# A change to a kernel

A Trainium2 kernel in Tile for eight cores. Each change is traced through the code before it is run; then its result is given, and at the end why.

## The inputs

From the reference program:

~~~python
D_MODEL = 1024
BATCH = 1
SEQ = 1024
DEPTH = 2
GRID_W = 64
CTX_LEN = 256
N_MIXERS = 4
MIX_CONV = 0
MIX_POOL = 1
MIX_MLA = 2
MIX_CHUNK = 3
BRANCH = D_MODEL
EPS = 1e-6
CONV_WIDTH = 31
POOL_WINDOWS = (2, 4, 8, 16)
POOL_GROUP = BRANCH // len(POOL_WINDOWS)
MLA_HEADS = D_MODEL // 128
MLA_NOPE = 128
MLA_ROPE = 64
MLA_V = 128
MLA_Q_RANK = 3 * D_MODEL // 8
MLA_KV_RANK = D_MODEL // 4
MLA_KVC = MLA_KV_RANK + MLA_ROPE
MLA_SCALE = (MLA_NOPE + MLA_ROPE) ** -0.5
ROPE_THETA = 10000.0
Q_BLOCK = 128
CHUNK = 128
CHUNK_GROUPS = 8
CHUNK_GC = BRANCH // CHUNK_GROUPS
kernel_name = 'hybrid_interleaved_diffusion_block'
_drawn_inputs = setup_float32
def setup_float32(seed: int = 0) -> dict:
    key = jax.random.key(0)
    ks = iter(jax.random.split(key, 40))
    def nrm(shape, s):
        return jax.random.normal(next(ks), shape, jnp.float32) * s
    nA, nB, nC, nD = (_n_layers_of(k) for k in range(N_MIXERS))
    D, E = D_MODEL, BRANCH
    HQK = MLA_HEADS * (MLA_NOPE + MLA_ROPE)
    HKV = MLA_HEADS * (MLA_NOPE + MLA_V)
    HV = MLA_HEADS * MLA_V
    return {
        'x': nrm((BATCH, SEQ, D), 1.0),
        'c': nrm((BATCH, D), 1.0),
        'ctx': nrm((BATCH, CTX_LEN, D), 1.0),
        'c_ctx': nrm((D,), 1.0),
        'norm_g': 1.0 + nrm((DEPTH, D), 0.05),
        'w_mod': nrm((DEPTH, D, 3 * D), 0.5 * D ** -0.5),
        'b_mod': nrm((DEPTH, 3 * D), 0.01),
        'cv_w_in': nrm((nA, D, 3 * E), D ** -0.5),
        'cv_dw': nrm((nA, CONV_WIDTH, E), CONV_WIDTH ** -0.5),
        'cv_db': nrm((nA, E), 0.01),
        'cv_ln_g': 1.0 + nrm((nA, E), 0.05),
        'cv_ln_b': nrm((nA, E), 0.01),
        'cv_w_out': nrm((nA, E, D), E ** -0.5),
        'pl_w_in': nrm((nB, D, 2 * E), D ** -0.5),
        'pl_w_grp': nrm((nB, len(POOL_WINDOWS), POOL_GROUP, POOL_GROUP), POOL_GROUP ** -0.5),
        'pl_scale': 1.0 + nrm((nB, E), 0.05),
        'pl_w_out': nrm((nB, E, D), E ** -0.5),
        'ml_w_in': nrm((nC, D, MLA_KVC + MLA_Q_RANK + HV), D ** -0.5),
        'ml_q_norm': 1.0 + nrm((nC, MLA_Q_RANK), 0.05),
        'ml_kv_norm': 1.0 + nrm((nC, MLA_KV_RANK), 0.05),
        'ml_w_uq': nrm((nC, MLA_Q_RANK, HQK), MLA_Q_RANK ** -0.5),
        'ml_w_ukv': nrm((nC, MLA_KV_RANK, HKV), MLA_KV_RANK ** -0.5),
        'ml_nope_norm': 1.0 + nrm((nC, 2, MLA_NOPE), 0.05),
        'ml_rope_norm': 1.0 + nrm((nC, 2, MLA_ROPE), 0.05),
        'ml_w_out': nrm((nC, HV, D), HV ** -0.5),
        'ch_w_in': nrm((nD, D, 3 * E), D ** -0.5),
        'ch_ln_g': 1.0 + nrm((nD, E), 0.05),
        'ch_ln_b': nrm((nD, E), 0.01),
        'ch_w_s': nrm((nD, CHUNK_GROUPS, CHUNK, CHUNK), CHUNK ** -0.5),
        'ch_b_s': 1.0 + nrm((nD, CHUNK, CHUNK_GROUPS), 0.05),
        'ch_w_out': nrm((nD, E, D), E ** -0.5),
    }
def setup_float32(seed=0):
    import zlib
    import numpy as np
    out = dict(_drawn_inputs(seed))
    spreads = {}
    factors = {'norm_g': 3.738,
     'b_mod': 6.801,
     'cv_db': 8.0,
     'cv_ln_g': 8.0,
     'cv_ln_b': 33.185,
     'pl_scale': 6.262}
    for name, (base, spread) in spreads.items():
        noise = np.random.default_rng([zlib.crc32(name.encode()), seed]).standard_normal(out[name].shape)
        drawn = base * np.exp(spread * noise) if base else spread * noise
        out[name] = jnp.asarray(drawn.astype(out[name].dtype))
    for name, factor in factors.items():
        out[name] = (out[name] * factor).astype(out[name].dtype)
    return out
def setup_inputs():
    return {k: jnp.asarray(v).astype(jnp.bfloat16) for k, v in setup_float32(0).items()}
~~~

## The kernel

This version passes the check below.

~~~python
import numpy as np
import ml_dtypes
import concourse.bass as bass
from concourse import mybir
from concourse.libnrt import PhysicalAddress, get_dma_mask_from_physical, logical_to_physical_core_id
BF = mybir.dt.bfloat16
F32 = mybir.dt.float32
ACT = mybir.ActivationFunctionType
ALU = mybir.AluOpType
AX = ("core_a", "core_b", "hbm")
EPS = 1e-6
P = 128
H = 144
def input_shard_spec():
    return {
        "x": (None, AX, None),
        "w_mod": (None, None, AX),
        "b_mod": (None, AX),
        "cv_dw": (None, None, AX),
        "cv_db": (None, AX),
    }
def _consts():
    bf = ml_dtypes.bfloat16
    cm = np.zeros((P, 256), np.float32)
    cm[:, :P] = np.eye(P)
    cm[np.arange(P), P + np.arange(P) % 32] = 1
    L = 1024
    tab = np.zeros((8, P, 544), np.float32)
    for core in range(8):
        t = core * P + np.arange(P)
        for g in range(4):
            h = 1 << g
            tab[core, :, g * P:(g + 1) * P] = 1.0 / (np.minimum(t + h, L) - np.maximum(t - h, 0))
        for w in range(2):
            i = core * P - 8 + 16 * w + np.arange(P)
            tab[core, :, 512 + w] = (i >= 0) & (i < L)
        for i in range(8):
            if core > 0:
                tab[core, (core - 1) * 16 + 8 + i, 514 + i] = 1
            if core < 7:
                tab[core, (core + 1) * 16 + i, 522 + i] = 1
    return cm.astype(bf), tab.reshape(8 * P, 544).astype(bf)
def kernel(tc, ins, outs):
    nc = tc.nc
    out = outs[0]
    cm_np, tab_np = _consts()
    cm_d = nc.inline_tensor(cm_np, name="cmask")
    tab_d = nc.inline_tensor(tab_np, name="ctab")
    G8 = [list(range(8))]
    V, S, T, PL = nc.vector, nc.scalar, nc.tensor, nc.gpsimd
    dma = nc.sync.dma_start
    dma2 = nc.scalar.dma_start
    pools = [tc.tile_pool(name="sb", bufs=1), tc.tile_pool(name="ps", bufs=8, space=bass.MemoryType.PSUM)]
    sb, pp = [p.__enter__() for p in pools]
    def st(shape, dt=BF, name=None, tag=None):
        return sb.tile(shape, dt, name=name, tag=tag or name)
    def ps(dt=F32, name="psb"):
        return pp.tile([P, 512 if dt == F32 else 1024], dt, name=name, tag="ps")
    def after(a, b, sync=False):
        cls = mybir.DependencyClass.Sync if sync else mybir.DependencyClass.NoSync
        tc.add_manual_dep(a.ins, b.ins.name, mybir.DependencyInfo(cls, mybir.DependencyReason.DATA), reason="order")
        return a
    vra = st([30, P], BF, "vra")
    cm = st([P, 256], BF, "cm")
    xo = st([P, 1024], BF, "xo")
    wm = [st([P, 8, 384], BF, f"wm{i}") for i in range(2)]
    wmr = [ins["w_mod"][i].rearrange("(k p) n -> p k n", p=P) for i in range(2)]
    dma(out=xo[:], in_=ins["x"][0])
    dma(out=cm[:], in_=cm_d[:, :])
    dma(out=wm[0][:], in_=wmr[0])
    ident = cm[:, 0:P]
    mask = cm[:, P:P + 32]
    ones = st([P, P], BF, "ones")
    V.memset(ones[:], 1.0)
    onesf = st([P, P], F32, "onesf")
    PL.memset(onesf[:], 1.0)
    nhalf = st([P, 2], F32, "nhalf")
    V.memset(nhalf[:], -0.5)
    warm = st([P, 1], BF, "warm")
    S.activation(warm[:], ones[:, 0:1], ACT.Silu)
    dma2(out=vra[0:8, :], in_=ins["c"][0].rearrange("(k p) -> k p", p=P))
    dma2(out=vra[8:24, :], in_=ins["norm_g"][:, :].rearrange("a (k p) -> (a k) p", p=P))
    dma2(out=vra[24:30, :], in_=ins["b_mod"][:, :].rearrange("a (m p) -> (a m) p", p=P))
    xe = st([16, 1024], BF, "xe")
    pid = nc.sync.partition_id()
    w0 = st([P, 8, 3, P], BF, "w0")
    wi = ins["cv_w_in"][0].rearrange("(k p) n -> p k n", p=P)
    def load_w0(j):
        return dma(out=w0[:, :, j, :], in_=wi[:, :, bass.ds(pid * P + j * 1024, P)])
    load_w0(1)
    dma(out=xe[0:8, :], in_=ins["x"][0, 0:8, :])
    dma(out=xe[8:16, :], in_=ins["x"][0, 120:128, :])
    vrb = st([32, P], BF, "vrb")
    PL.memset(vrb[:], 0.0)
    dwr = st([31, P], BF, "dwr")
    dma(out=dwr[:], in_=ins["cv_dw"][0])
    dma(out=vrb[0:8, :], in_=ins["cv_ln_g"][0].rearrange("(k p) -> k p", p=P))
    dma(out=vrb[8:16, :], in_=ins["cv_ln_b"][0].rearrange("(k p) -> k p", p=P))
    dma(out=vrb[24:25, :], in_=ins["cv_db"][:, :])
    marks = st([P, 16], BF, "marks")
    nmark = [0]
    def mark():
        n = nmark[0]
        nmark[0] += 1
        return after(PL.memset(marks[0:1, n:n + 1], 0.0), cc.last_trigger)
    xg = [st([P, 8, 2, P], BF, f"xg{i}") for i in range(4)]
    modg = [st([P, 8, 3], F32, f"modg{i}") for i in range(2)]
    edg = st([P, 1024], BF, "edg")
    sgr = st([P, 8, H], BF, "sgr")
    yrx = st([P, 8, H + 4], BF, "yrx")
    V.memset(yrx[:], 1.0)
    yr = yrx[:, :, 2:H + 2]
    shared = xg + modg + [edg, sgr, yrx]
    ctx = tc.collective(replica_groups=G8, shared_outs=[t[:] for t in shared], sems=len(shared) + 4)
    cc = ctx.__enter__()
    sem = {id(t): s for t, s in zip(shared, cc.sems)}
    fsem = cc.sems[len(shared):]
    def gather(dst, src, pat):
        inc = cc.remote_dma_broadcast_einops(dst[:], src, remote_sem=sem[id(dst)], repeat=pat)
        cc.wait_inc(sem[id(dst)], inc, acquire=[dst[:]])
        return mark()
    def a2a(dst, src_tile):
        src = src_tile[:]
        src = bass.AP(src.tensor, src.offset, [list(src.ap[0]), [P, 8], [1, H]])
        view = dst[:, :, 2:H + 2] if dst is yrx else dst[:]
        inc = cc.remote_dma_broadcast_einops(view, src, remote_sem=sem[id(dst)],
                                             rearrange="R p S f -> S p R f")
        cc.wait_inc(sem[id(dst)], inc, acquire=[dst[:]])
        return mark()
    def spin(n, src, dep=None, w=512):
        pj = ps(F32, "pj")
        for _ in range(n):
            r = T.matmul(pj[:, 0:w], ident, src, start=True, stop=True)
            if dep is not None:
                after(r, dep)
        return r
    ss2 = st([P, 2], F32, "ss2")
    ssx = st([P, 1], F32, "ssx")
    junk = st([P, 512], BF, "junk")
    junk2 = st([P, 512], BF, "junk2")
    S.activation(junk[:], xo[:, 0:512], ACT.Square, accum_out=ss2[:, 0:1])
    V.scalar_tensor_tensor(junk2[:], xo[:, 512:1024], 1.0, xo[:, 512:1024], ALU.mult, ALU.mult, accum_out=ss2[:, 1:2])
    V.tensor_tensor(ssx[:], ss2[:, 0:1], ss2[:, 1:2], ALU.add)
    rx = st([P, 1], F32, "rx")
    V.tensor_scalar(rx[:], ssx[:], 1.0 / 1024, EPS, ALU.mult, ALU.add)
    PL.tensor_tensor(rx[:], rx[:], nhalf[:, 0:1], ALU.pow)
    xh = st([P, 1024], BF, "xh")
    xs = st([P, 8, P], BF, "xs")
    def send_x(i):
        c = slice(256 * i, 256 * i + 256)
        V.tensor_scalar(xh[:, c], xo[:, c], rx[:], None, ALU.mult)
        tp = ps(BF, "tp")
        for j in range(2):
            T.transpose(tp[:, j * P:(j + 1) * P], xh[:, (2 * i + j) * P:(2 * i + j + 1) * P], ident)
        (S.copy if i == 1 else V.tensor_copy)(xs[:, 2 * i:2 * i + 2, :].rearrange("p k f -> p (k f)"), tp[:, 0:256])
        return gather(xg[i], xs[:, 2 * i:2 * i + 2, :], "R p k f -> S p R k f")
    cp0 = send_x(0)
    tv = ps(BF, "tv")
    T.transpose(tv[:, 0:30], vra[:, :], ident[0:30, 0:30])
    vec = st([P, 30], F32, "vec")
    V.tensor_copy(vec[:], tv[:, 0:30])
    sc_ = st([P, 8], BF, "silc")
    S.activation(sc_[:], vec[:, 0:8], ACT.Silu)
    mods = [st([P, 3], F32, f"mods{i}") for i in range(2)]
    def mod(i, dep=None):
        pm = ps(F32, "pm")
        for m in range(3):
            for k in range(8):
                r = T.matmul(pm[:, m:m + 1], wm[i][:, k, m * P:(m + 1) * P], sc_[:, k:k + 1], start=k == 0, stop=k == 7)
                if dep is not None:
                    after(r, dep)
        V.tensor_tensor(mods[i][:], pm[:, 0:3], vec[:, 24 + 3 * i:27 + 3 * i], ALU.add)
        gather(modg[i], mods[i][:], "R p m -> S p R m")
    def mod_vec(i, dep=None):
        A = st([P, 8], F32, f"A{i}")
        mg = modg[i][:].rearrange("p r m -> p (r m)")
        a = V.scalar_tensor_tensor(A[:], mg[:, 8:16], 1.0, vec[:, 8 + 8 * i:16 + 8 * i], ALU.add, ALU.mult)
        if dep is not None:
            after(a, dep)
        return A, mg[:, 0:8], mg[:, 16:24]
    mod(0)
    A0, sh0, gt0 = mod_vec(0)
    after(load_w0(0), cp0, True)
    send_x(1)
    send_x(2)
    cp3 = send_x(3)
    after(load_w0(2), cp3, True)
    xT = st([P, 8, H], BF, "xT")
    tp = ps(BF, "tp")
    for k in range(8):
        T.transpose(tp[:, k * P:(k + 1) * P], xo[:, k * P:(k + 1) * P], ident)
    S.copy(xT[:, :, 8:136], tp[:, :].rearrange("p (k f) -> p k f", k=8))
    after(dma(out=wm[1][:], in_=wmr[1]), cp3, True)
    tab = st([P, 544], BF, "tab")
    after(dma(out=tab[:], in_=tab_d[bass.ds(pid * P, P), :]), cp3, True)
    val, sel = tab[:, 512:514], tab[:, 514:530]
    wo0 = st([P, 8, 1024], BF, "wo0")
    wo1 = st([P, 8, 1024], BF, "wo1")
    wpl = st([P, 8, 2048], BF, "wpl")
    wgrp = st([P, 4, 2, 256], BF, "wgrp")
    plsb = st([P, 1024], BF, "plsb")
    wo0r = ins["cv_w_out"][0].rearrange("(k p) n -> p k n", p=P)
    wo1r = ins["pl_w_out"][0].rearrange("(k p) n -> p k n", p=P)
    wplr = ins["pl_w_in"][0].rearrange("(k p) n -> p k n", p=P)
    for hh in range(2):
        s4 = slice(4 * hh, 4 * hh + 4)
        after(dma(out=wo0[:, s4, :], in_=wo0r[:, s4, :]), cp3, True)
    after(dma(out=wgrp[:], in_=ins["pl_w_grp"][0].rearrange("g (c p) n -> p g c n", p=P)), cp3, True)
    after(dma(out=plsb[:], in_=ins["pl_scale"][:, :].broadcast_to([P, 1024])), cp3, True)
    sh0b = st([P, 8], BF, "sh0b")
    V.tensor_copy(sh0b[:], sh0)
    w0s = st([P, 3, 8, P], BF, "w0s")
    def scale_w0(j):
        for k in range(8):
            w = V.tensor_scalar(w0s[:, j, k, :], w0[:, k, j, :], A0[:, k:k + 1], None, ALU.mult)
            if j == 2:
                after(w, bacp)
    bias0 = st([P, 3], F32, "bias0")
    scale_w0(1)
    scale_w0(0)
    onw = st([P, 512], BF, "onw")
    PL.memset(onw[:], 1.0)
    pin = [[ps(F32, "pin") for _ in range(2)] for _ in range(2)]
    def inproj(acc, j, h, i, last=True):
        r = None
        for kk in range(2):
            k = 2 * i + kk
            r = T.matmul(acc[:, :], w0s[:, j, k, :], xg[i][:, 4 * h:4 * h + 4, kk, :], start=k == 0, stop=last and k == 7)
        return r
    def inproj_h(h, i):
        inproj(pin[h][1], 1, h, i)
        r = inproj(pin[h][0], 0, h, i, False)
        if i == 3:
            r = T.matmul(pin[h][0][:, :], dba[:], onw[:], start=False, stop=True)
        return r
    pb0 = ps(F32, "pb0")
    def bias_mm(n, j, dep):
        for k in range(8):
            m = T.matmul(pb0[:, n:n + 1], w0[:, k, j, :], sh0b[:, k:k + 1], start=k == 0, stop=k == 7, skip_group_check=True)
            after(m, dep)
        return m
    for h in range(2):
        pinb = inproj(pin[h][1], 1, h, 0)
    tvb = ps(BF, "tvb")
    after(T.transpose(tvb[:, 0:32], vrb[:, :], ident[0:32, 0:32]), pinb)
    pdw = ps(F32, "pdw")
    for p in range(4):
        for j in range(4):
            m = T.matmul(pdw[32 * p:32 * p + 32, 8 * j:8 * j + 8], dwr[:, 32 * j:32 * j + 32], ident[0:31, p:32:4],
                     start=True, stop=True, tile_position=(0, 32 * p), skip_group_check=True)
            after(m, pinb)
    bias_mm(0, 1, pinb)
    spin(1, xo[:, 0:512], m)
    for h in range(2):
        pin0 = inproj(pin[h][0], 0, h, 0)
    bias_mm(2, 0, pin0)
    for i in (1, 2):
        for h in range(2):
            inproj_h(h, i)
    V.tensor_scalar(bias0[:, 0:1], pb0[:, 0:1], 0.5, None, ALU.mult)
    V.tensor_copy(bias0[:, 2:3], pb0[:, 2:3])
    dba = st([P, P], BF, "dba")
    bacp = V.tensor_scalar(dba[:], ident, bias0[:, 2:3], None, ALU.mult)
    vecb = st([P, 32], F32, "vecb")
    V.tensor_copy(vecb[:], tvb[:, 0:32])
    lng, lnb, db = vecb[:, 0:8], vecb[:, 8:16], vecb[:, 24:25]
    dwt = st([P, 4, 8], BF, "dwt")
    S.copy(dwt[:].rearrange("p j q -> p (j q)"), pdw[:, 0:32])
    w4 = st([P, 4, 8, 32], BF, "w4")
    for j in range(4):
        V.tensor_tensor(w4[:, j], dwt[:, j, :].unsqueeze(2).broadcast_to([P, 8, 32]),
                         mask.unsqueeze(1).broadcast_to([P, 8, 32]), ALU.mult)
    for h in range(2):
        lastab = inproj_h(h, 3)
    scale_w0(2)
    bias_mm(1, 2, lastab)
    V.tensor_copy(bias0[:, 1:2], pb0[:, 1:2])
    YW = 1024 + 32
    y4 = st([P, 4, YW], BF, "y4")
    PL.memset(y4[:, :, 0:16], 0.0)
    PL.memset(y4[:, :, 1024:YW], 0.0)
    th = st([P, 1024], BF, "th")
    yg = st([P, 1024], BF, "yg")
    sgp = st([P, 1024 + 16], BF, "sgp")
    ycp = st([P, 1024 + 16], BF, "ycp")
    for t in (sgp, ycp):
        PL.memset(t[:, 0:8], 0.0)
        PL.memset(t[:, 1032:1040], 0.0)
    for h in range(2):
        sl = slice(512 * h, 512 * h + 512)
        S.activation(th[:, sl], pin[h][1][:, :], ACT.Tanh, scale=0.5, bias=bias0[:, 0:1])
        V.scalar_tensor_tensor(yg[:, sl], th[:, sl], 1.0, pin[h][0][:, :], ALU.add, ALU.mult)
    for h in range(2):
        sl = slice(512 * h, 512 * h + 512)
        n = 0
        for p in range(4):
            for j in range(4):
                eng = (V, V, PL, V, V, S, V, V, PL, V, S, V, (V, PL)[h], V, S, PL)[n]
                n += 1
                o, i_ = y4[32 * p:32 * p + 32, j, 15 - p + 512 * h:15 - p + 512 * h + 512], yg[32 * j:32 * j + 32, sl]
                cpy = (S.copy if eng is S else eng.tensor_copy)(o, i_)
                if eng is S:
                    lastcp = cpy
    pgc = {}
    def gmm(h, ks, dep):
        if h not in pgc:
            pgc[h] = ps(F32, "pgc")
        for k in ks:
            m = T.matmul(pgc[h][:, :], w0s[:, 2, k, :], xg[k // 2][:, 4 * h:4 * h + 4, k % 2, :], start=k == 0, stop=k == 7)
            after(m, dep)
        return m
    def gact(h):
        after(S.activation(sgp[:, 8 + 512 * h:520 + 512 * h], pgc[h][:, :], ACT.Silu, bias=bias0[:, 1:2]), lastcp)
    mod(1, lastab)
    gather(edg, xe[:], "R p f -> S (R p) f")
    gmm(0, range(4), lastab)
    for c0, cn in ((0, 480), (480, 272), (752, 272)):
        pc = ps(F32, "pc")
        for q in range(8):
            for j in range(4):
                lastc = T.matmul(pc[32 * j:32 * j + 32, 0:cn], w4[:, j, q, :], y4[:, j, c0 + 4 * q:c0 + 4 * q + cn],
                                 start=q == 0, stop=q == 7, tile_position=(0, 32 * j))
        if c0 == 480:
            yev = V.tensor_scalar(ycp[:, 8 + c0:8 + c0 + cn], pc[:, 0:cn], 0.5, db, ALU.mult, ALU.add)
        else:
            S.activation(ycp[:, 8 + c0:8 + c0 + cn], pc[:, 0:cn], ACT.Identity, scale=0.5, bias=db)
    evm = a2a(yrx, ycp)
    gmm(0, range(4, 8), lastc)
    gact(0)
    gmm(1, range(4), lastc)
    for g in range(4):
        wg = V.tensor_tensor(wgrp[:, g], wgrp[:, g], plsb[:, 256 * g:256 * g + 256].unsqueeze(1).broadcast_to([P, 2, 256]), ALU.mult)
        after(wg, yev)
    idA, idB = ident, cm[:, 112:128]
    def gram(pq, src, k):
        a, b = src[:, k, 0:P], src[:, k, 16:H]
        T.matmul(pq[:, 0:P], a, a, start=k == 0, stop=k == 7, skip_group_check=True)
        return T.matmul(pq[:, P:H], b, src[:, k, P:H], start=False, stop=k == 7, skip_group_check=True)
    def diag_of(pq, dst):
        V.scalar_tensor_tensor(junk[:, 0:P], pq[:, 0:P], 1.0 / 1024, idA, ALU.mult, ALU.mult, accum_out=dst[:, 0:1])
        V.scalar_tensor_tensor(junk[:, P:H], pq[:, P:H], 1.0 / 1024, idB, ALU.mult, ALU.mult, accum_out=dst[:, 1:2])
    def spread(col, dt, name, dep=None, vdep=None):
        d = st([P, H], dt, name)
        v = V.tensor_scalar(d[:, 0:P], idA, col[:, 0:1], None, ALU.mult)
        if vdep is not None:
            after(v, vdep)
        S.activation(d[:, P:H], idB, ACT.Copy, scale=col[:, 1:2])
        pb = ps(F32, "pb")
        r = T.matmul(pb[:, 0:H], (ones if dt == BF else onesf)[:], d[:], start=True, stop=True)
        if dep is not None:
            after(r, dep)
        return pb[:, 0:H], r
    pgr = ps(F32, "pgr")
    for r in range(8):
        T.matmul(pgr[:, 0:P + 1], yrx[:, r, 2:P + 2], yrx[:, r, 1:P + 2], start=r == 0, stop=r == 7, skip_group_check=True)
        lastgr = T.matmul(pgr[:, P + 1:H + 2], yrx[:, r, 18:H + 2], yrx[:, r, P + 2:H + 3], start=False, stop=r == 7,
                          skip_group_check=True)
    gmm(1, range(4, 8), lastgr)
    gact(1)
    evg = a2a(sgr, sgp)
    mu = st([P, 2], F32, "mu")
    m2 = st([P, 2], F32, "m2")
    rs = st([P, 2], F32, "rs")
    V.tensor_scalar(mu[:], pgr[:, 0:H + 2:H + 1], 1.0 / 1024, None, ALU.mult)
    V.scalar_tensor_tensor(m2[:], mu[:], 1.0, mu[:], ALU.mult, ALU.mult)
    diag_of(pgr[:, 1:H + 1], rs)
    V.tensor_scalar(m2[:], m2[:], EPS, None, ALU.subtract)
    for w in range(2):
        eps = V.tensor_scalar(rs[:, w:w + 1], rs[:, w:w + 1], m2[:, w:w + 1], EPS, ALU.subtract, ALU.max)
    PL.tensor_tensor(rs[:], rs[:], nhalf[:], ALU.pow)
    pmu, pbm = spread(mu, BF, "dmu", None, eps)
    mub = st([P, H], BF, "mub")
    S.copy(mub[:], pmu)
    spin(4, w0s[:, 0, 0:4, :], pbm)
    prs, pbr = spread(rs, BF, "drs")
    rsb = st([P, H], BF, "rsb")
    rsc = V.tensor_copy(rsb[:], prs)
    ph = ps(F32, "ph")
    for k in range(8):
        m = T.matmul(ph[:, 16 * k:16 * k + 16], edg[:, k * P:(k + 1) * P], sel, start=True, stop=True)
        after(m, pbr)
    spin(6, w0s[:, 0, 0:4, :], pbr)
    u = st([P, 8, H], BF, "u")
    z = st([P, 8, H], BF, "z")
    po = [ps(F32, "po") for _ in range(3)]
    def reg(banks, d, w):
        return banks[d // 3][:, (d % 3) * w:(d % 3 + 1) * w]
    for q in range(4):
        s2 = slice(2 * q, 2 * q + 2)
        after(V.tensor_tensor(u[:, s2], yr[:, s2], mub[:].unsqueeze(1).broadcast_to([P, 2, H]), ALU.subtract), eps)
    def z_mult(q):
        s2 = slice(2 * q, 2 * q + 2)
        V.tensor_tensor(u[:, s2], u[:, s2], rsb[:].unsqueeze(1).broadcast_to([P, 2, H]), ALU.mult)
        if q % 2:
            for k in (2 * q, 2 * q + 1):
                V.tensor_scalar(u[:, k, :], u[:, k, :], lng[:, k:k + 1], lnb[:, k:k + 1], ALU.mult, ALU.add)
            S.activation(z[:, s2], u[:, s2], ACT.Silu)
        else:
            for k in (2 * q, 2 * q + 1):
                S.activation(z[:, k, :], u[:, k, :], ACT.Silu, scale=lng[:, k:k + 1], bias=lnb[:, k:k + 1])
    def z_gate(q):
        s2 = slice(2 * q, 2 * q + 2)
        (PL if q == 1 else V).tensor_tensor(z[:, s2], z[:, s2], sgr[:, s2], ALU.mult)
        for k in (2 * q, 2 * q + 1):
            for d in range(8):
                T.matmul(reg(po, d, H), wo0[:, k, d * P:(d + 1) * P], z[:, k, :], start=k == 0 and d % 3 == 0, stop=k == 7,
                         skip_group_check=True)
    z_mult(0)
    z_mult(1)
    z_gate(0)
    z_mult(2)
    z_gate(1)
    z_mult(3)
    z_gate(2)
    z_gate(3)
    A1, sh1, gt1 = mod_vec(1, rsc)
    x1a = st([P, 8, H], BF, "x1a")
    x1n = st([P, 8, P + 4], BF, "x1n")
    V.tensor_copy(x1n[:, :, P:P + 1], sh1.unsqueeze(2))
    ph3 = ph[:, 0:P].rearrange("p (k f) -> p k f", k=8)
    V.tensor_copy(xT[:, :, 0:8], ph3[:, :, 0:8])
    V.tensor_copy(xT[:, :, 136:144], ph3[:, :, 8:16])
    for hh, k0, k1, dep in ((0, 0, 2, evm), (0, 2, 4, evm), (0, 4, 8, evg), (1, 0, 4, evg), (1, 4, 8, evg)):
        after(dma(out=wpl[:, k0:k1, 1024 * hh:1024 * hh + 1024], in_=wplr[:, k0:k1, 1024 * hh:1024 * hh + 1024]), dep, True)
    for hh in range(2):
        s4 = slice(4 * hh, 4 * hh + 4)
        after(dma(out=wo1[:, s4, :], in_=wo1r[:, s4, :]), evg, True)
    x1t = st([P, 8, H], BF, "x1t")
    GW = P + 1
    pv = {g: ps(F32, "pv") for g in (1, 3, 2, 0)}
    pr = ps(F32, "pr")
    def v_mm(g, ks):
        for k in ks:
            for n in range(2):
                c = 2 * g + n
                m = T.matmul(pv[g][:, n * H:(n + 1) * H], wpl[:, k, c * P:(c + 1) * P], x1a[:, k, :],
                             start=k == 0 and n == 0, stop=k == 7, skip_group_check=True)
        return m
    for d in range(8):
        V.scalar_tensor_tensor(x1t[:, d, :], reg(po, d, H), gt0[:, d:d + 1], xT[:, d, :], ALU.mult, ALU.add)
        S.activation(x1a[:, d, :], x1t[:, d, :], ACT.Copy, scale=A1[:, d:d + 1])
        gram(pr, x1t, d)
        if d >= 5:
            for g in (1, 3, 2, 0):
                v_mm(g, (d - 5,))
    for g in (1, 3, 2, 0):
        v_mm(g, (3,))
    r1 = st([P, 2], F32, "r1")
    diag_of(pr, r1)
    V.tensor_scalar(r1[:], r1[:], EPS, None, ALU.add)
    PL.tensor_tensor(r1[:], r1[:], nhalf[:], ALU.pow)
    V.tensor_tensor(r1[:], r1[:], val, ALU.mult)
    lastv = v_mm(1, range(4, 8))
    pr1, pbv = spread(r1, F32, "dr1", lastv)
    r1b = st([P, H], BF, "r1b")
    V.tensor_copy(r1b[:], pr1)
    for g in (3, 2, 0):
        v_mm(g, range(4, 8))
    bias1 = st([P, 8], F32, "bias1")
    sg1 = st([P, 8, P], BF, "sg1")
    vt = st([P, 8, H], BF, "vt")
    s_a = st([P, 8, H], BF, "s_a")
    s_b = st([P, 8, H], BF, "s_b")
    pd = st([P, 8, P], BF, "pd")
    def v_evict(g):
        t2 = slice(2 * g, 2 * g + 2)
        V.tensor_tensor(vt[:, t2], pv[g][:, 0:2 * H].rearrange("p (n f) -> p n f", n=2),
                        r1b[:].unsqueeze(1).broadcast_to([P, 2, H]), ALU.mult)
    def pooled(g):
        t2 = slice(2 * g, 2 * g + 2)
        E = PL if g == 1 else V
        cur, lo, hi, sh = vt, 0, H, 1
        nxt = s_a
        for lev in range(g + 1):
            a = 1 if lev == 0 else sh // 2
            b = 0 if lev == 0 else sh // 2
            lo2, hi2 = lo + a, hi - b
            E.tensor_tensor(nxt[:, t2, lo2:hi2], cur[:, t2, lo2 - a:hi2 - a], cur[:, t2, lo2 + b:hi2 + b], ALU.add)
            cur, nxt = nxt, (s_b if nxt is s_a else s_a)
            lo, hi, sh = lo2, hi2, sh * 2
        E.tensor_tensor(nxt[:, t2, 8:136], cur[:, t2, 8:136],
                        tab[:, g * P:(g + 1) * P].unsqueeze(1).broadcast_to([P, 2, P]), ALU.mult)
        E.tensor_tensor(pd[:, t2], nxt[:, t2, 8:136], vt[:, t2, 8:136], ALU.subtract)
    v_evict(1)
    pooled(1)
    for hh in range(4):
        s2 = slice(2 * hh, 2 * hh + 2)
        V.tensor_tensor(x1n[:, s2, 0:P], x1a[:, s2, 8:136], r1b[:, 8:136].unsqueeze(1).broadcast_to([P, 2, P]), ALU.mult)
    for g in (3, 2, 1, 0):
        pq = ps(F32, "pq")
        for n in range(2):
            c = 2 * g + n
            for k in range(8):
                T.matmul(pq[:, n * GW:(n + 1) * GW], wpl[:, k, 1024 + c * P:1024 + (c + 1) * P], x1n[:, k, 0:GW],
                         start=k == 0, stop=k == 7, skip_group_check=True)
        pq3 = pq[:, 0:2 * GW].rearrange("p (n f) -> p n f", n=2)
        S.copy(bias1[:, 2 * g:2 * g + 2].unsqueeze(2), pq3[:, :, P:P + 1])
        for n in range(2):
            c = 2 * g + n
            S.activation(sg1[:, c, :], pq3[:, n, 0:P], ACT.Silu, bias=bias1[:, c:c + 1])
    v_evict(3)
    v_evict(2)
    pooled(3)
    pooled(2)
    v_evict(0)
    pooled(0)
    y1 = st([P, 8, P], BF, "y1")
    for g in (3, 2, 1, 0):
        pw = ps(F32, "pw")
        for n in range(2):
            for c in range(2):
                T.matmul(pw[:, n * P:(n + 1) * P], wgrp[:, g, c, n * P:(n + 1) * P], pd[:, 2 * g + c, :],
                         start=c == 0, stop=c == 1, skip_group_check=True)
        t2 = slice(2 * g, 2 * g + 2)
        V.tensor_tensor(y1[:, t2], pw[:, 0:256].rearrange("p (n f) -> p n f", n=2), sg1[:, t2], ALU.mult)
    fs = st([P, 1024], BF, "fs")
    x2 = st([P, 8, P], BF, "x2")
    def finish_q(q, dep):
        pt = ps(BF, "pt")
        for n in range(2):
            d = 2 * q + n
            t = T.transpose(pt[:, n * P:(n + 1) * P], x2[:, d, :], ident)
            if dep is not None:
                after(t, dep)
        S.copy(fs[:, 256 * q:256 * q + 256], pt[:, 0:256])
    pf = [ps(F32, "pf") for _ in range(4)]
    def out_mm(q, ks):
        for n in range(2):
            d = 2 * q + n
            for k in ks:
                r = T.matmul(pf[q][:, n * P:(n + 1) * P], wo1[:, k, d * P:(d + 1) * P], y1[:, k, :],
                             start=n == 0 and k == 6, stop=k == 1, skip_group_check=True)
            if 1 in ks:
                V.scalar_tensor_tensor(x2[:, d, :], pf[q][:, n * P:(n + 1) * P], gt1[:, d:d + 1], x1t[:, d, 8:136], ALU.mult, ALU.add)
        return r
    KA, KB = (6, 7, 4, 5), (2, 3, 0, 1)
    out_mm(0, KA)
    for q in range(4):
        out_mm(q, KB)
        if q < 3:
            mid = out_mm(q + 1, KA)
            finish_q(q, mid)
    finish_q(3, None)
    for arm in tc.SwitchCoreId([mybir.EngineType.Pool]):
        me = arm.logical % 8
        base = arm.logical - me
        def phys(r):
            return logical_to_physical_core_id(base + r, arm.node_id_4, trn_type="TRN2")
        masks = [get_dma_mask_from_physical(phys(r), phys(0)) for r in range(8)]
        pa = PhysicalAddress.from_phys(phys(0), node_id=arm.node_id_4)
        for q in range(4):
            if me:
                cc.remote_dma(xg[q][:, me].rearrange("p k f -> p (k f)"), fs[:, 256 * q:256 * q + 256], remote_sem=fsem[q],
                              pid=pa.pnc, routing_id=pa.rid, dma_engine_mask=masks[me])
            else:
                cc.wait_inc(fsem[q], sum(bin(m).count("1") for m in masks[1:]), acquire=[xg[q][:]])
    for q in range(2):
        (dma2 if q else dma)(out=out[0, 0:P, 512 * q:512 * q + 512], in_=fs[:, 512 * q:512 * q + 512])
    orow = out[0].rearrange("(r p) n -> p r n", p=P)
    for q in range(4):
        c = slice(256 * q, 256 * q + 256)
        dma(out=orow[:, 1:8, c], in_=xg[q][:, 1:8].rearrange("p r k f -> p r (k f)"))
    ctx.__exit__(None, None, None)
    for p in reversed(pools):
        p.__exit__(None, None, None)
~~~

## The check

Each version is built for the chip and then run in the instruction-level simulator with its race detector on. The run must end, and the outputs must be finite and agree with the reference within bounds. A version can fail by a data race, a semaphore race, a deadlock, NaN or inf, wrong values, a read of memory that it has not written, or a refusal by the build. The simulator fills memory that was never written with NaN and refuses most reads of bytes that still belong to an earlier tile. Tile gives a tile its slot at its first write; tiles of one tag take their slots in the order in which the code first writes them, while other ready work may be reordered; a deadlock over slots is found when the kernel is built.

## Change 1, to the kernel above

~~~diff
--- before.py
+++ after.py
@@ -66,6 +66,7 @@
     wm = [st([P, 8, 384], BF, f"wm{i}") for i in range(2)]
     wmr = [ins["w_mod"][i].rearrange("(k p) n -> p k n", p=P) for i in range(2)]
     dma(out=xo[:], in_=ins["x"][0])
+    dma(out=vra[0:8, :], in_=ins["c"][0].rearrange("(k p) -> k p", p=P))
     dma(out=cm[:], in_=cm_d[:, :])
     dma(out=wm[0][:], in_=wmr[0])
     ident = cm[:, 0:P]
@@ -77,10 +78,9 @@
     nhalf = st([P, 2], F32, "nhalf")
     V.memset(nhalf[:], -0.5)
     warm = st([P, 1], BF, "warm")
-    S.activation(warm[:], ones[:, 0:1], ACT.Silu)
-    dma2(out=vra[0:8, :], in_=ins["c"][0].rearrange("(k p) -> k p", p=P))
-    dma2(out=vra[8:24, :], in_=ins["norm_g"][:, :].rearrange("a (k p) -> (a k) p", p=P))
-    dma2(out=vra[24:30, :], in_=ins["b_mod"][:, :].rearrange("a (m p) -> (a m) p", p=P))
+    wact = S.activation(warm[:], ones[:, 0:1], ACT.Silu)
+    after(dma2(out=vra[8:24, :], in_=ins["norm_g"][:, :].rearrange("a (k p) -> (a k) p", p=P)), wact)
+    after(dma2(out=vra[24:30, :], in_=ins["b_mod"][:, :].rearrange("a (m p) -> (a m) p", p=P)), wact)
     xe = st([16, 1024], BF, "xe")
     pid = nc.sync.partition_id()
     w0 = st([P, 8, 3, P], BF, "w0")
@@ -180,8 +180,8 @@
         return A, mg[:, 0:8], mg[:, 16:24]
     mod(0)
     A0, sh0, gt0 = mod_vec(0)
-    after(load_w0(0), cp0, True)
-    send_x(1)
+    cp1 = send_x(1)
+    after(load_w0(0), cp1, True)
     send_x(2)
     cp3 = send_x(3)
     after(load_w0(2), cp3, True)
@@ -193,7 +193,7 @@
     after(dma(out=wm[1][:], in_=wmr[1]), cp3, True)
     tab = st([P, 544], BF, "tab")
     after(dma(out=tab[:], in_=tab_d[bass.ds(pid * P, P), :]), cp3, True)
-    val, sel = tab[:, 512:514], tab[:, 514:530]
+    sel = tab[:, 514:530]
     wo0 = st([P, 8, 1024], BF, "wo0")
     wo1 = st([P, 8, 1024], BF, "wo1")
     wpl = st([P, 8, 2048], BF, "wpl")
@@ -239,8 +239,12 @@
             m = T.matmul(pb0[:, n:n + 1], w0[:, k, j, :], sh0b[:, k:k + 1], start=k == 0, stop=k == 7, skip_group_check=True)
             after(m, dep)
         return m
-    for h in range(2):
-        pinb = inproj(pin[h][1], 1, h, 0)
+    for i in range(2):
+        for h in range(2):
+            pinb = inproj(pin[h][1], 1, h, i)
+    for i in range(2):
+        for h in range(2):
+            pin0 = inproj(pin[h][0], 0, h, i, False)
     tvb = ps(BF, "tvb")
     after(T.transpose(tvb[:, 0:32], vrb[:, :], ident[0:32, 0:32]), pinb)
     pdw = ps(F32, "pdw")
@@ -250,13 +254,9 @@
                      start=True, stop=True, tile_position=(0, 32 * p), skip_group_check=True)
             after(m, pinb)
     bias_mm(0, 1, pinb)
-    spin(1, xo[:, 0:512], m)
+    bias_mm(2, 0, pin0)
     for h in range(2):
-        pin0 = inproj(pin[h][0], 0, h, 0)
-    bias_mm(2, 0, pin0)
-    for i in (1, 2):
-        for h in range(2):
-            inproj_h(h, i)
+        inproj_h(h, 2)
     V.tensor_scalar(bias0[:, 0:1], pb0[:, 0:1], 0.5, None, ALU.mult)
     V.tensor_copy(bias0[:, 2:3], pb0[:, 2:3])
     dba = st([P, P], BF, "dba")
@@ -288,19 +288,20 @@
         PL.memset(t[:, 1032:1040], 0.0)
     for h in range(2):
         sl = slice(512 * h, 512 * h + 512)
-        S.activation(th[:, sl], pin[h][1][:, :], ACT.Tanh, scale=0.5, bias=bias0[:, 0:1])
+        tha = S.activation(th[:, sl], pin[h][1][:, :], ACT.Tanh, scale=0.5, bias=bias0[:, 0:1])
         V.scalar_tensor_tensor(yg[:, sl], th[:, sl], 1.0, pin[h][0][:, :], ALU.add, ALU.mult)
     for h in range(2):
         sl = slice(512 * h, 512 * h + 512)
         n = 0
         for p in range(4):
             for j in range(4):
-                eng = (V, V, PL, V, V, S, V, V, PL, V, S, V, (V, PL)[h], V, S, PL)[n]
+                eng = (V, S, PL, V, S, V, V, PL, V, S, V, PL, V, S, V, (V, PL)[h])[n]
                 n += 1
                 o, i_ = y4[32 * p:32 * p + 32, j, 15 - p + 512 * h:15 - p + 512 * h + 512], yg[32 * j:32 * j + 32, sl]
                 cpy = (S.copy if eng is S else eng.tensor_copy)(o, i_)
                 if eng is S:
                     lastcp = cpy
+                    after(cpy, tha)
     pgc = {}
     def gmm(h, ks, dep):
         if h not in pgc:
@@ -336,9 +337,13 @@
         a, b = src[:, k, 0:P], src[:, k, 16:H]
         T.matmul(pq[:, 0:P], a, a, start=k == 0, stop=k == 7, skip_group_check=True)
         return T.matmul(pq[:, P:H], b, src[:, k, P:H], start=False, stop=k == 7, skip_group_check=True)
-    def diag_of(pq, dst):
-        V.scalar_tensor_tensor(junk[:, 0:P], pq[:, 0:P], 1.0 / 1024, idA, ALU.mult, ALU.mult, accum_out=dst[:, 0:1])
-        V.scalar_tensor_tensor(junk[:, P:H], pq[:, P:H], 1.0 / 1024, idB, ALU.mult, ALU.mult, accum_out=dst[:, 1:2])
+    ids = st([P, P], BF, "ids")
+    V.tensor_scalar(ids[:], ident, 1.0 / 1024, None, ALU.mult)
+    def diag_of(pq, dst, add):
+        V.scalar_tensor_tensor(junk[:, 0:P], pq[:, 0:P], 1024 * add, ids[:], ALU.add, ALU.mult, accum_out=dst[:, 0:1])
+        V.scalar_tensor_tensor(junk[:, P:H], pq[:, P:H], 1024 * add, ids[:, 112:128], ALU.add, ALU.mult, accum_out=dst[:, 1:2])
+    val = st([P, 2], F32, "val")
+    V.tensor_copy(val[:], tab[:, 512:514])
     def spread(col, dt, name, dep=None, vdep=None):
         d = st([P, H], dt, name)
         v = V.tensor_scalar(d[:, 0:P], idA, col[:, 0:1], None, ALU.mult)
@@ -363,14 +368,14 @@
     rs = st([P, 2], F32, "rs")
     V.tensor_scalar(mu[:], pgr[:, 0:H + 2:H + 1], 1.0 / 1024, None, ALU.mult)
     V.scalar_tensor_tensor(m2[:], mu[:], 1.0, mu[:], ALU.mult, ALU.mult)
-    diag_of(pgr[:, 1:H + 1], rs)
+    diag_of(pgr[:, 1:H + 1], rs, 0.0)
     V.tensor_scalar(m2[:], m2[:], EPS, None, ALU.subtract)
     for w in range(2):
         eps = V.tensor_scalar(rs[:, w:w + 1], rs[:, w:w + 1], m2[:, w:w + 1], EPS, ALU.subtract, ALU.max)
     PL.tensor_tensor(rs[:], rs[:], nhalf[:], ALU.pow)
     pmu, pbm = spread(mu, BF, "dmu", None, eps)
     mub = st([P, H], BF, "mub")
-    S.copy(mub[:], pmu)
+    V.tensor_copy(mub[:], pmu)
     spin(4, w0s[:, 0, 0:4, :], pbm)
     prs, pbr = spread(rs, BF, "drs")
     rsb = st([P, H], BF, "rsb")
@@ -379,7 +384,7 @@
     for k in range(8):
         m = T.matmul(ph[:, 16 * k:16 * k + 16], edg[:, k * P:(k + 1) * P], sel, start=True, stop=True)
         after(m, pbr)
-    spin(6, w0s[:, 0, 0:4, :], pbr)
+    spin(7, w0s[:, 0, 0:4, :], pbr)
     u = st([P, 8, H], BF, "u")
     z = st([P, 8, H], BF, "z")
     po = [ps(F32, "po") for _ in range(3)]
@@ -387,7 +392,7 @@
         return banks[d // 3][:, (d % 3) * w:(d % 3 + 1) * w]
     for q in range(4):
         s2 = slice(2 * q, 2 * q + 2)
-        after(V.tensor_tensor(u[:, s2], yr[:, s2], mub[:].unsqueeze(1).broadcast_to([P, 2, H]), ALU.subtract), eps)
+        after((PL if q > 1 else V).tensor_tensor(u[:, s2], yr[:, s2], mub[:].unsqueeze(1).broadcast_to([P, 2, H]), ALU.subtract), eps)
     def z_mult(q):
         s2 = slice(2 * q, 2 * q + 2)
         V.tensor_tensor(u[:, s2], u[:, s2], rsb[:].unsqueeze(1).broadcast_to([P, 2, H]), ALU.mult)
@@ -400,11 +405,12 @@
                 S.activation(z[:, k, :], u[:, k, :], ACT.Silu, scale=lng[:, k:k + 1], bias=lnb[:, k:k + 1])
     def z_gate(q):
         s2 = slice(2 * q, 2 * q + 2)
-        (PL if q == 1 else V).tensor_tensor(z[:, s2], z[:, s2], sgr[:, s2], ALU.mult)
+        zl = (PL if q == 1 else V).tensor_tensor(z[:, s2], z[:, s2], sgr[:, s2], ALU.mult)
         for k in (2 * q, 2 * q + 1):
             for d in range(8):
                 T.matmul(reg(po, d, H), wo0[:, k, d * P:(d + 1) * P], z[:, k, :], start=k == 0 and d % 3 == 0, stop=k == 7,
                          skip_group_check=True)
+        return zl
     z_mult(0)
     z_mult(1)
     z_gate(0)
@@ -412,14 +418,14 @@
     z_gate(1)
     z_mult(3)
     z_gate(2)
-    z_gate(3)
-    A1, sh1, gt1 = mod_vec(1, rsc)
+    zl = z_gate(3)
+    A1, sh1, gt1 = mod_vec(1, zl)
     x1a = st([P, 8, H], BF, "x1a")
     x1n = st([P, 8, P + 4], BF, "x1n")
-    V.tensor_copy(x1n[:, :, P:P + 1], sh1.unsqueeze(2))
+    after(V.tensor_copy(x1n[:, :, P:P + 1], sh1.unsqueeze(2)), zl)
     ph3 = ph[:, 0:P].rearrange("p (k f) -> p k f", k=8)
-    V.tensor_copy(xT[:, :, 0:8], ph3[:, :, 0:8])
-    V.tensor_copy(xT[:, :, 136:144], ph3[:, :, 8:16])
+    after(V.tensor_copy(xT[:, :, 0:8], ph3[:, :, 0:8]), zl)
+    after(V.tensor_copy(xT[:, :, 136:144], ph3[:, :, 8:16]), zl)
     for hh, k0, k1, dep in ((0, 0, 2, evm), (0, 2, 4, evm), (0, 4, 8, evg), (1, 0, 4, evg), (1, 4, 8, evg)):
         after(dma(out=wpl[:, k0:k1, 1024 * hh:1024 * hh + 1024], in_=wplr[:, k0:k1, 1024 * hh:1024 * hh + 1024]), dep, True)
     for hh in range(2):
@@ -446,15 +452,18 @@
     for g in (1, 3, 2, 0):
         v_mm(g, (3,))
     r1 = st([P, 2], F32, "r1")
-    diag_of(pr, r1)
-    V.tensor_scalar(r1[:], r1[:], EPS, None, ALU.add)
+    diag_of(pr, r1, EPS)
     PL.tensor_tensor(r1[:], r1[:], nhalf[:], ALU.pow)
-    V.tensor_tensor(r1[:], r1[:], val, ALU.mult)
-    lastv = v_mm(1, range(4, 8))
-    pr1, pbv = spread(r1, F32, "dr1", lastv)
+    dr1 = st([P, H], F32, "dr1")
+    V.tensor_scalar(dr1[:, 0:P], idA, r1[:, 0:1], val[:, 0:1], ALU.mult, ALU.mult)
+    V.tensor_scalar(dr1[:, P:H], idB, r1[:, 1:2], val[:, 1:2], ALU.mult, ALU.mult)
+    v_mm(1, range(4, 8))
+    lastv = v_mm(3, range(4, 8))
+    pb1 = ps(F32, "pb1")
+    after(T.matmul(pb1[:, 0:H], onesf[:], dr1[:], start=True, stop=True), lastv)
     r1b = st([P, H], BF, "r1b")
-    V.tensor_copy(r1b[:], pr1)
-    for g in (3, 2, 0):
+    V.tensor_copy(r1b[:], pb1[:, 0:H])
+    for g in (2, 0):
         v_mm(g, range(4, 8))
     bias1 = st([P, 8], F32, "bias1")
     sg1 = st([P, 8, P], BF, "sg1")
@@ -494,9 +503,9 @@
                 T.matmul(pq[:, n * GW:(n + 1) * GW], wpl[:, k, 1024 + c * P:1024 + (c + 1) * P], x1n[:, k, 0:GW],
                          start=k == 0, stop=k == 7, skip_group_check=True)
         pq3 = pq[:, 0:2 * GW].rearrange("p (n f) -> p n f", n=2)
-        S.copy(bias1[:, 2 * g:2 * g + 2].unsqueeze(2), pq3[:, :, P:P + 1])
         for n in range(2):
             c = 2 * g + n
+            S.copy(bias1[:, c:c + 1], pq3[:, n, P:P + 1])
             S.activation(sg1[:, c, :], pq3[:, n, 0:P], ACT.Silu, bias=bias1[:, c:c + 1])
     v_evict(3)
     v_evict(2)
@@ -524,22 +533,28 @@
                 after(t, dep)
         S.copy(fs[:, 256 * q:256 * q + 256], pt[:, 0:256])
     pf = [ps(F32, "pf") for _ in range(4)]
+    prev = [None]
     def out_mm(q, ks):
         for n in range(2):
             d = 2 * q + n
             for k in ks:
                 r = T.matmul(pf[q][:, n * P:(n + 1) * P], wo1[:, k, d * P:(d + 1) * P], y1[:, k, :],
                              start=n == 0 and k == 6, stop=k == 1, skip_group_check=True)
+                if prev[0] is not None:
+                    after(r, prev[0])
+                prev[0] = r
             if 1 in ks:
                 V.scalar_tensor_tensor(x2[:, d, :], pf[q][:, n * P:(n + 1) * P], gt1[:, d:d + 1], x1t[:, d, 8:136], ALU.mult, ALU.add)
         return r
     KA, KB = (6, 7, 4, 5), (2, 3, 0, 1)
     out_mm(0, KA)
-    for q in range(4):
+    out_mm(1, KA)
+    out_mm(0, KB)
+    finish_q(0, out_mm(1, KB))
+    for q in (2, 3):
+        mid = out_mm(q, KA)
+        finish_q(q - 1, mid)
         out_mm(q, KB)
-        if q < 3:
-            mid = out_mm(q + 1, KA)
-            finish_q(q, mid)
     finish_q(3, None)
     for arm in tc.SwitchCoreId([mybir.EngineType.Pool]):
         me = arm.logical % 8
~~~

### Trace

1. Hunks in order.
- `vra[0:8]` moves to the sync queue; the two other `vra` loads get NoSync edges after `wact`.
- `load_w0(0)` waits on `cp1` instead of `cp0`.
- `val` is no longer a view of `tab`.
- In-projection matmuls are reordered over `pin`, `tvb`, `pdw`, `pb0` (tag `ps`); one `spin` goes.
- `tha` is introduced, the 16-entry engine tuple for the `y4` copies changes, and S copies follow `tha`.
- `ids` [128,128] bf16 and `val` [128,2] F32 are new; `diag_of` takes `add`.
- The `rs` call passes 0.0; the `mub` copy goes to V; the spin is 7.
- The `u` subtraction for q=2,3 goes to PL.
- `z_gate` returns `zl`; `mod_vec(1)` and three V copies follow it.
- `r1`: separate EPS add and val multiply removed; `dr1` built by two two-scalar ops; `pb1` replaces `spread`.
- `bias1` is copied per column.
- The `out_mm` chain `prev` is added and the output loop reordered.

2. `vra` rows 0:8, 8:24 and 24:30 are still all written before `T.transpose(tv[:, 0:30], vra[:, :], ...)`. `wact` is on the same ACT queue as both `dma2` calls and reads only `ones`. No cycle arises.

3. `load_w0(0)` after `cp1`: could SP wait on something queued behind it? `cp1` is a Pool memset following the trigger of `xg[1]`. That needs `xh`, `ident` and `xs[:, 2:4]`, fed by the `xo` and `cm` DMAs issued earlier on SP. `scale_w0(0)` and `bias_mm(2, 0, ...)` read `w0[:, :, 0, :]` after the load in code order, so Tile orders them. Closed.

4. In-projection sums. For `pin[h][1]`: i=0,1 give k=0..3, `inproj_h(h, 2)` gives 4,5, i=3 gives 6,7 with stop at 7. `start` occurs only at k=0. For `pin[h][0]`: k=0..3 with `last=False`, then 4,5, then 6,7, then the `dba` matmul with stop. Each k appears once. `dba` is written before the i=3 calls in code. `pin0` and `pinb` are defined before use.

5. PSUM slots there: first writes are pin[0][1], pin[1][1], pin[0][0], pin[1][0], tvb, pdw, pb0, which is seven of eight. Do their releases depend on an eighth holder? `tvb` and `pdw` leave by copies to `vecb` and `dwt`; the pins leave by `th` and `yg`; `pb0` leaves by `bias0`. None needs a new PSUM tile. `pb0` columns 0, 2, 1 are each finished groups, and `start` clears written bits, not data (the Trainium skill, PSUM page). Closed.

6. Engine tuple: V,S,PL,V / S,V,V,PL / V,S,V,PL / V,S,V,(V or PL): 16 entries, n=0..15. First trip p=0, j=0 writes y4[0:32, 0, 15:527]; a middle one n=7 (p=1, j=3) on PL writes y4[32:64, 3, 14:526] from yg[96:128]; the last n=15, h=1 writes y4[96:128, 3, 524:1036]. All operands are SBUF, so PL is legal. `tha` holds the h=1 tanh, earlier on S, and needs only `pin[1][1]` and `bias0`. `lastcp` is set at n=13. Closed.

7. PL subtraction for q=2,3: inputs `yr` and `mub` are SBUF, output `u` is SBUF. The edge from `eps` on V is NoSync, an ordering wish only; data comes through `mub`, which Tile tracks. V's `mub` copy reads PSUM, which V may.

8. `zl` edges: `z_gate(3)` uses V, so all are V to V. They delay release of `ph`. Does anything before `zl` need that slot? The live tiles before `zl` are `ph` and three `po`; `pgr`, `pb` and `pj` have readers or matmuls that do not wait on `zl`. Later `po` (3), `pr` (1) and `pv` (4) make eight, and `ph` frees through the two `xT` copies after `zl`. `zl` needs only `u`, `z`, `sgr`. No cycle.

9. `diag_of` now: `(pq + 1024*add) * ids`, summed along the row. `ids` is identity/1024, exact in bf16. For the first column, row p meets ids[p,p]=1/1024, giving pq[p,p]/1024 + add: as intended. For the second column the mask is `ids[:, 112:128]`, whose row p is nonzero only for p >= 112. What do rows 0..111 receive? Every product is (value + 1024*EPS)*0 = 0, so dst[p,1] = 0 exactly, with no EPS.

10. For `rs` this is harmless: add is 0.0, `m2` is subtracted, and `ALU.max` with EPS keeps every row at least EPS.

11. For `r1` the following line used to be `V.tensor_scalar(r1[:], r1[:], EPS, None, ALU.add)`, which put EPS in rows 0..111 of column 1. It is removed. The next line is `PL.tensor_tensor(r1[:], r1[:], nhalf[:], ALU.pow)` with `nhalf` = -0.5. Row 0, column 1: 0 ** -0.5 = inf. Row 111 likewise. Row 112: (pr[112,128]/1024 + EPS) ** -0.5, finite.

12. Does the inf get masked? `V.tensor_scalar(dr1[:, P:H], idB, r1[:, 1:2], val[:, 1:2], ALU.mult, ALU.mult)`: in row 0 `idB` is 0 in all 16 columns, so 0*inf = NaN in dr1[0:112, 128:144]. A mask by multiplication does not remove it. Scalars are both F32, so the operand rule holds and the instruction runs.

13. `T.matmul(pb1[:, 0:H], onesf[:], dr1[:], ...)` sums the 128 rows: columns 128..143 of `pb1` are NaN on every partition. `r1b[:, 128:144]` is NaN. `x1n[:, s2, 0:P]` multiplies by `r1b[:, 8:136]`, so tokens 120..127 become NaN; `vt` is NaN there too. `sg1`, `y1`, `x2` and `fs` carry it into rows of the output on each core. Nothing on that path is a max or select that would drop it.

14. `val` and `ids` are written by V from `tab` and `ident` before their reads. `idB` is the 112:128 slice, aligned with `ids[:, 112:128]`. `pb1`: after the `po` tiles have been read, slots are available. `bias1[:, c:c + 1]` is written just before the Silu that reads it; both columns are covered over n=0,1.

15. `out_mm`: order pf0 KA, pf1 KA, pf0 KB, pf1 KB, finish 0, then q=2 KA, finish 1, KB, q=3 KA, finish 2, KB, finish 3. Each q gets k = 6,7,4,5,2,3,0,1. `start` is only at n=0, k=6; n=1 finds clear bits and overwrites. The `prev` chain follows code order on one engine. Each `finish_q` has both `x2` columns written before it. No fault.

16. Weighing: queues, PSUM slots and edges close. The sole fault is the EPS folded under the mask: rows 0..111 of `r1[:, 1]` are exactly zero, the power gives inf, and 0*inf gives NaN. It depends on neither schedule nor input values and occurs on all eight cores. The forecast is a failure by inf and NaN at `r1` and `dr1`.

Verdict before the run: it produces NaN or inf (chance of passing: 3 in 100).

### Result

The version produced NaN or inf.

~~~text
concourse.bass_interp.WorkerFailure: Worker process crashed during simulation: 1 (exit code 1), 2 (exit code 1), 3 (exit code 1), 4 (exit code 1), 5 (exit code 1), 6 (exit code 1), 7 (exit code 1), 8 (exit code 1)
Worker 1 raised bass_rust.NonfiniteError: r1_835 has 112 nonfinite elements, 87.5%
(The other workers' errors are in this exception's `raised`, and on stderr.)
~~~

## Trying a fix

Steps 9 to 12 of the trace found this. The 112 nonfinite elements are rows 0 to 111 of r1[:, 1]; 87.5% is 112 of 128, so the access counted was one column, likely the scalar of the second dr1 line. A repair can make those rows positive before the pow.

~~~diff
--- before.py
+++ after.py
@@ -454,4 +454,5 @@
     r1 = st([P, 2], F32, "r1")
     diag_of(pr, r1, EPS)
+    V.tensor_scalar(r1[:, 1:2], r1[:, 1:2], EPS, None, ALU.max)
     PL.tensor_tensor(r1[:], r1[:], nhalf[:], ALU.pow)
     dr1 = st([P, H], F32, "dr1")
~~~

Rows 0 to 111 of column 1 become EPS, so the power gives about 1000 and the zeros of idB cancel it. Rows 112 to 127 already hold a mean square plus EPS and keep their values up to rounding. Column 0 and the rs call need nothing. The patch adds no tile and one dependent V instruction. The remaining risk is a fault after dr1, in the reordered output loop or pb1, that the first stop hid. Chance of passing: 91 in 100.

The patched version passed the check.

The run confirms that `ALU.max` with EPS on column 1 ends the nonfinite values and that nothing they hid fails the check; the patched version was not run on a chip. The patch cures the fault and keeps EPS folded into `diag_of`. It gives up part of the change: one dependent V instruction stands again before the pow. The output loop, `pb1` and the other hunks were not tested alone, so none of them is proven separately.

## Why change 1 failed

The rule that decides the case is arithmetic from the code: a constant added before a multiplicative mask is lost wherever the mask is all zero. Before the change, `V.tensor_scalar(r1[:], r1[:], EPS, None, ALU.add)` protected these rows by adding EPS after the mask. The `rs` call keeps its own protection, the `ALU.max` with EPS.

A chip would be harmed too if its pow yields inf as the simulator's does, which was not run.

The trace in hindsight. The forecast was right. Step 9 decided it by finding the masked sums exactly zero, and step 11 carried that through the pow. The eight failed workers match step 16. Steps 12 and 13, the NaN in `dr1` and beyond, were not seen in a run, since the simulator stopped at `r1`. The patched version keeps the queue, PSUM slot and `out_mm` changes closed in steps 3 to 8 and 15; its pass agrees with those steps in the simulator, for all of them together.

To carry over. When an epsilon is folded into a fused add-then-mask reduction, check the rows whose mask is all zero: they lose the epsilon, and a following negative power gives inf, which a later multiplication by zero does not remove.
